# A change to a kernel

A Trainium2 kernel in Tile. Each change is traced through the code before it is run; then its result is given, and at the end why.

## The inputs

From the reference program:

~~~python
D_MODEL = 1024
BATCH = 1
SEQ = 512
DEPTH = 1
DEC_BATCH = 8
DEC_SEQ = 8
PAST_LEN = 4096
PAGE_SIZE = 128
P_DIM = 256
H_A = 4
DH_A = 64
E_A = 2 * DH_A
H_R = 4
K_R = 128
V_R = 128
HGRN_CHUNK = 32
Q_BLOCK = 128
N_GROUPS = 4
EXPERTS_PER_GROUP = 4
N_EXPERTS = N_GROUPS * EXPERTS_PER_GROUP
TOP_K = 2
D_EXPERT = 256
ROPE_THETA = 10000.0
EPS = 1e-6
NEG_INF = -1e30
ATT_WIDTH = H_A * E_A
REC_WIDTH = H_R * V_R
IN_WIDTHS = (2 * H_A * DH_A, 2 * H_A * DH_A, H_A * E_A, H_R * K_R, H_R * K_R, H_R * V_R, H_R * V_R, D_MODEL, D_MODEL)
D_IN = sum(IN_WIDTHS)
kernel_name = 'diffattn_hgrn2_hmoe_hybrid_step'
~~~

The reference program's inputs, by name, type and shape:

~~~text
x_prompt: float32 [1, 512, 1024]
x_sample: float32 [8, 8, 1024]
p_prompt: float32 [1, 1, 512, 256]
p_sample: float32 [1, 8, 8, 256]
cache_k: float32 [1, 320, 128, 4, 2, 64]
cache_v: float32 [1, 320, 128, 4, 128]
state_hgrn: float32 [1, 8, 4, 128, 128]
page_table: int32 [8, 32]
g_mix: float32 [1, 1024]
w_in: float32 [1, 1024, 5632]
lam: float32 [1, 4, 64]
g_subln: float32 [1, 128]
lb_param: float32 [2, 512]
g_rec: float32 [1, 128]
w_branch_a: float32 [1, 512, 1024]
w_branch_r: float32 [1, 512, 1024]
w_out: float32 [1, 1024, 1024]
g_ffn: float32 [1, 1024]
w_route_group: float32 [1, 1024, 4]
b_route_group: float32 [1, 4]
w_route_expert: float32 [1, 1024, 16]
b_route_expert: float32 [1, 16]
w_exp_gate: float32 [1, 16, 1024, 256]
w_exp_up: float32 [1, 16, 1024, 256]
w_exp_down: float32 [1, 16, 256, 1024]
g_ple: float32 [1, 1024]
w_ple_gate: float32 [1, 1024, 1024]
w_ple: float32 [1, 256, 1024]
g_final: float32 [1024]
~~~

## The kernel

This version passes the check below. Parts that the changes do not touch are left out, as marked.

~~~python
from collections import defaultdict
from contextlib import ExitStack
import numpy as np
import concourse.bass as bass
import concourse.tile as tile
from concourse import mybir
F32 = mybir.dt.float32
F32R = mybir.dt.float32r
BF = mybir.dt.bfloat16
I32 = mybir.dt.int32
AF = mybir.ActivationFunctionType
ALU = mybir.AluOpType
AX = mybir.AxisListType
PSUM = bass.MemoryType.PSUM
D = 1024
SEQ = 512
NB = 8
T = 8
NT = SEQ + NB * T
HALF = NT // 2
PAST = 4096
PAGE = 128
NPG = PAST // PAGE
H = 4
DH = 64
E = 128
C = 32
EPS = 1e-6
NEG = -1e30
NE = 16
DE = 256
MAXOV = 8
NTL = NE + MAXOV
ISD = 0.125
LAM_INIT = 0.2
TOK = [(0, 128), (128, 128), (256, 128), (384, 128), (512, 64)]
def _consts():
    p = np.arange(128)
    c = {}
    pos = np.concatenate([np.arange(SEQ), np.tile(PAST + np.arange(T), NB)]).astype(np.float32)
# ... lines 41 to 43 left out
    c["sin"] = np.sin(ang) * np.where(p % 64 < 32, -1.0, 1.0)[:, None]
    c["ident"] = np.eye(128)
    c["causal"] = np.where(p[None, :] <= p[:, None], 0.0, NEG)
    s, t = p[:, None], p[None, :]
# ... lines 48 to 59 left out
    hh, low, tt = p // 32, p % 32 < 16, (p % 32) // 2
    c["emat"] = np.concatenate([np.arange(4)[:, None] == hh[None, :], np.zeros((124, 128))], 0)
    c["esel"] = (np.arange(4)[None, :] == hh[:, None]) & low[:, None]
    ht = np.arange(32)
# ... lines 64 to 75 left out
        c[f"rep{dh}"] = m
    return {k: np.asarray(v, np.float32) for k, v in c.items()}
CONST = _consts()
CA = ["cos", "sin"]
CR = ["rep0", "rep1"]
CC = ["upper", "lane128", "iota128"]
CB = [k for k in CONST if k not in CA + CR + CC]
COFF = {}
for _grp in (CA, CR, CC, CB):
    _o = 0
    for _k in _grp:
        COFF[_k] = (_o, CONST[_k].shape[1])
        _o += CONST[_k].shape[1]
ORDER = [("kv", h) for h in range(4)] + [("r", h) for h in range(4)]
def _in_cols():
    base = {"q": 0, "k": 512, "v": 1024, "qr": 1536, "fr": 2048, "ir": 2560, "gr": 3072, "ga": 3584, "gg": 4608}
    order = [("q", h) for h in range(4)]
    for x in ORDER:
        order += [("k", x[1]), ("v", x[1])] if x[0] == "kv" else [(w, x[1]) for w in ("fr", "qr", "ir", "gr")]
    order += [("gg", m) for m in range(8)] + [("ga", m) for m in range(8)]
    return order, [base[w] + j * 128 for w, j in order]
IN_ORDER, IN_COLS = _in_cols()
IN_AT = {x: i for i, x in enumerate(IN_ORDER)}
CHUNKS = [("in", i) for i in range(44)] + [("br", i) for i in range(8)] + [("out", i) for i in range(8)]
CH_AT = {x: i for i, x in enumerate(CHUNKS)}
SM = {}
_o = 0
for _k, _n in (("g_mix", 8), ("g_subln", 1), ("g_rec", 1), ("lb", 8), ("g_ffn", 8)):
    SM[_k] = (_o, _n)
    _o += _n
NSM = _o
def wkey(tl):
    return ("e", tl) if tl < NE else ("f", tl - NE)
def _morder():
    r = []
    for tl in range(NE):
        r += [wkey(tl) + (0,), wkey(tl) + (1,)] + ([wkey(tl - 1) + (2,)] if tl else [])
        if tl == 4:
            r.append(("pl",))
    return r + [wkey(NE - 1) + (2,)] + [wkey(NE) + (c,) for c in range(3)] + [("pg", c) for c in range(4)]
MORDER = _morder()
class Event:
    def __init__(self):
        self.t = None
class Lane:
    def __init__(self, gen, prio, t=0.0):
        self.gen, self.prio, self.t, self.wait, self.done, self.eng = gen, prio, t, None, Event(), None
def _free(ap):
    return int(np.prod(ap.shape[1:]))
class Engine:
    def __init__(self, k, eng, cost):
        self.k, self.eng, self.cost, self.clk = k, eng, cost, 0.0
    def __getattr__(self, name):
        f = getattr(self.eng, name)
        def g(*a, **kw):
            lane = self.k.lane
            if "dma" in name:
                out = kw.get("out", a[0] if a else None)
                d = self.k.dma
                d.clk = max(d.clk, lane.t, self.k.pe.clk) + int(np.prod(out.shape)) * 4 / 350e3
                lane.t, lane.eng = d.clk + 2.0, None
            else:
                hop = 0.0 if lane.eng is None else (0.0 if self is self.k.pe else 0.06) if lane.eng is self else 0.2
                self.clk = max(self.clk, lane.t + hop) + self.cost(name, a, kw)
                lane.t, lane.eng = self.clk, self
            return f(*a, **kw)
        return g
def _cost_pe(name, a, kw):
    out, lhs, rhs = a[0], a[1], a[2]
    if name == "transpose":
        return 0.109
    m, n = _free(lhs), _free(rhs)
    if rhs.dtype == F32R:
        return 0.212 if m > 64 and n <= 128 else n / 2400 + 0.003
    if rhs.dtype == F32:
        if m <= 32:
            return max(0.066, n / 2050)
        return n / 600 + 0.004 if n >= 128 or m <= 64 else 0.425
    return max(n / 2400, 0.03)
def _cost_dve(name, a, kw):
    n = _free(kw.get("in_", a[1]) if name.startswith("reduce") or name == "tensor_reduce" else a[0])
    return 0.07 + n * (0.00104 if name not in ("reciprocal", "tensor_tensor_scan") else 0.0021)
def _cost_act(name, a, kw):
    return 0.05 + _free(a[0]) * 0.00088 + (0.2 if "accum_out" in kw else 0.0)
class NC:
    pass
class Kern:
    def __init__(self, tc, a, o):
# ... lines 164 to 166 left out
        nc = self.nc = NC()
        nc.raw = r
        self.dma = Engine(self, None, None)
        nc.tensor = self.pe = Engine(self, r.tensor, _cost_pe)
# ... lines 171 to 174 left out
        self.lanes, self.lane = [], None
        self.cap, self.used = {}, {}
        self.sure, self.held = {"qkv": 2, "attn": 5, "hgrn": 3}, 0
    def spawn(self, gen, prio):
        l = Lane(gen, prio, self.lane.t if self.lane else 0.0)
        self.lanes.append(l)
        return l.done
    def run_lanes(self, until=None):
        while self.lanes if until is None else any(e.t is None for e in until):
            ok = [l for l in self.lanes if self.can(l)]
            if not ok:
                raise RuntimeError(f"lanes stuck: {[(l.gen.__name__, l.wait) for l in self.lanes]} {self.used}")
            now = [l for l in ok if l.t <= self.pe.clk]
            if now:
                l = min(now, key=lambda x: x.prio)
            else:
                l = min(ok, key=lambda x: x.t)
                self.pe.clk = l.t
            self.lane = l
# ... lines 194 to 200 left out
    def can(self, l):
        w = l.wait
        if w is None:
            return True
        if isinstance(w, Event):
            if w.t is None:
                return False
            l.t = max(l.t, w.t)
            l.wait = None
            return True
        return self.used[w[0]] + (w[1]() if callable(w[1]) else w[1]) <= self.cap[w[0]]
    def set(self, ev):
        ev.t = self.lane.t
    def free(self, tag, n=1):
        self.used[tag] -= n
        assert self.used[tag] >= 0
    def take(self, tag):
        self.used[tag] += 1
        assert self.used[tag] <= self.cap[tag], tag
    def pool(self, st, name, tags, **kw):
        p = st.enter_context(self.tc.tile_pool(name=name, bufs=1, **kw))
        for k, v in tags.items():
            self.cap[k], self.used[k] = v, 0
            self.pools[k] = p
    def tl(self, tag, shape, dt=F32):
        self.n += 1
        self.take(tag)
        return self.pools[tag].tile(list(shape), dt, name=f"{tag}_{self.n}", tag=tag, bufs=self.cap[tag])
    def f(self, dt=F32, w=NT):
        return self.tl("F", [128, w], dt)
    def t(self, pool, shape, dt=F32, tag=None):
        self.n += 1
        return pool.tile(list(shape), dt, name=f"{tag}_{self.n}", tag=tag)
    def small(self, shape, dt=F32, tag="sm"):
        self.n += 1
        w = int(np.prod(shape[1:]))
        return self.pS.tile(list(shape), dt, name=f"{tag}_{self.n}", tag=f"{tag}{w}", bufs=8 if tag == "sm" and w <= 16 else 4 if tag == "oh" else 1 if tag in ("al", "w", "wx", "d") else 2)
    def cb(self, k):
        o, n = COFF[k]
        return (self.constc if k in CC else self.constb)[:, o:o + n]
    def aside(self, f):
        t, eng = self.lane.t, self.lane.eng
        f()
        e, self.lane.t, self.lane.eng = self.lane.t + 0.2, t, eng
        return e
    def split(self, hi, lo, src):
        self.nc.scalar.copy(hi, src)
        self.nc.vector.tensor_tensor(lo, src, hi.bitcast(F32), op=ALU.subtract)
    def rsqrt(self, x, shape):
        nc = self.nc
        ti = self.small(shape, I32, "ni")
        y = self.small(shape, F32, "ny")
        tm = self.small(shape, F32, "nt")
        nc.vector.tensor_scalar(ti, x.bitcast(I32), 1, None, op0=ALU.logical_shift_right)
        nc.vector.tensor_scalar(y.bitcast(I32), ti, -1, 0x5F3759DF, op0=ALU.mult, op1=ALU.add)
        for _ in range(3):
            nc.vector.tensor_tensor(tm, x, y, op=ALU.mult)
            nc.vector.scalar_tensor_tensor(tm, tm, -0.5, y, op0=ALU.mult, op1=ALU.mult)
            nc.vector.scalar_tensor_tensor(y, tm, 1.5, y, op0=ALU.add, op1=ALU.mult)
        return y
    def rstd(self, ss, n, shape):
        x = self.small(shape, F32, "nx")
        self.nc.vector.tensor_scalar(x, ss, 1.0 / n, EPS, op0=ALU.mult, op1=ALU.add)
        return self.rsqrt(x, shape)
# ... lines 265 to 287 left out
        scr = self.small([128, DH])
# ... lines 289 to 301 left out
        lb = self.smalls[:, SM["lb"][0]:SM["lb"][0] + 8].rearrange("p (a h) -> p a h", a=2)
# ... lines 303 to 319 left out
        nc.vector.tensor_scalar(hg, self.smalls[:, SM["g_rec"][0]:SM["g_rec"][0] + 1], 0.5, None, op0=ALU.mult)
# ... lines 321 to 324 left out
        self.smalls = self.t(self.pK, [128, NSM], F32, "smalls")
# ... lines 326 to 344 left out
        self.lane.t = 0.0
        pss = self.tl("aux", [128, 8])
        def square(k):
            nc.scalar.activation(xr[k], xr[k], AF.Square)
        def add(k):
            nc.vector.tensor_tensor(xr[k - 1], xr[k - 1], xr[k], op=ALU.add)
# ... lines 351 to 356 left out
            def parts():
                nc.scalar.activation(h, xr[k], AF.Copy, scale=g)
                if k:
                    self.aside(lambda: square(k - 1))
                nc.vector.scalar_tensor_tensor(l, xr[k], g, h.bitcast(F32), op0=ALU.mult, op1=ALU.subtract)
                self.set(self.xev[k])
                if k and k % 2 == 0:
                    self.aside(lambda: add(k - 1))
# ... lines 365 to 367 left out
        self.lane.t = e
# ... lines 369 to 387 left out
            nc.vector.tensor_scalar(dg, self.cb("ident"), r[:, i:i + 1], None, op0=ALU.mult)
# ... lines 389 to 398 left out
    def lane_setup(self):
        yield self.cbev
        self.setup_pages()
        self.set(self.kvgo)
        yield self.rbev
        yield from self.setup_rest()
        self.set(self.setev)
    def issue_w(self, j):
        i, c = j // 2, slice(j % 2 * 512, j % 2 * 512 + 512)
        raw = self.tl("raw", [128, 512])
        src = self.a["w_" + CHUNKS[i][0]][CHUNKS[i][1]]
        e = self.aside(lambda: self.nc.sync.dma_start(raw, src[:, c]))
        self.wraw.append(raw)
        self.wrev[j].t = e
    def lane_wdma(self):
        nc = self.nc
        yield self.go
        for j in range(2, 120):
            yield ("raw", 1)
            self.issue_w(j)
            if j == 3:
                self.cosT, self.sinT = self.f(), self.f()
                nc.gpsimd.dma_start(self.cosT, self.a["consta"][:, 0])
                nc.gpsimd.dma_start(self.sinT, self.a["consta"][:, 1])
# ... lines 423 to 443 left out
        sl = [slice(0, HALF), slice(HALF, NT)]
        c = CH_AT["in", i]
        yield self.wev[2 * c]
        hi, lo = (x.rearrange("p (k c) -> p k c", k=8) for x in self.wsp[c])
# ... lines 448 to 479 left out
    def lane_late(self, i, z, a, b):
        yield self.rbev
        self.nc.vector.tensor_tensor(z[:, a:b], z[:, a:b], self.rb[:, a:b], op=ALU.mult)
        self.set(self.zev[i])
    def lane_main(self):
        for i in range(44):
            yield from self.in_proj(i)
        self.free("H", 8)
        yield from self.branches()
        yield from self.out_proj()
    def to_tok(self, z, tok, tail):
        nc = self.nc
        ident = self.cb("ident")
        yield ("aux", 2)
        p1, p2 = self.tl("aux", (128, 4, 128)), self.tl("aux", (128, 128))
        for i in range(4):
            nc.tensor.transpose(p1[:, i], z[:, i * 128:(i + 1) * 128], ident)
        nc.tensor.transpose(p2[:64], z[:, 512:], ident)
        nc.scalar.copy(tok, p1)
        nc.vector.tensor_copy(tail, p2[:64])
        self.free("aux", 2)
    def rope(self, x, c0, c1, sh):
        nc = self.nc
        rot = self.rot[:, :_free(x)]
        rv = rot if sh is None else rot.rearrange("p (h n) -> p h n", h=sh)
        tab = lambda t: t[:, c0:c1] if sh is None else t[:, None, c0:c1].to_broadcast([128, sh, c1 - c0])
        for i in range(4):
            j = i ^ 1
            nc.scalar.copy(rv[32 * i:32 * i + 32], x[32 * j:32 * j + 32])
        nc.vector.tensor_tensor(x, x, tab(self.cosT), op=ALU.mult)
        nc.vector.tensor_tensor(rv, rv, tab(self.sinT), op=ALU.mult)
        nc.vector.tensor_tensor(x, x, rv, op=ALU.add)
# ... lines 512 to 594 left out
    def lane_mid(self, waits, st):
# ... lines 596 to 600 left out
        self.pT = self.ctx.enter_context(self.tc.tile_pool(name="pT", bufs=1, side="right"))
# ... lines 602 to 638 left out
        nc.scalar.activation(s, s, AF.Exp, scale=ISD)
# ... lines 640 to 647 left out
        nc.tensor.transpose(pt, s, self.cb("ident"))
# ... lines 649 to 700 left out
            nc.tensor.matmul(pm, m1, self.cb("ident"), start=True, stop=True)
# ... lines 702 to 708 left out
            nc.tensor.matmul(pb, mb, self.cb("ident")[:4, :4], start=True, stop=True)
# ... lines 710 to 757 left out
    def lane_batches(self):
        yield self.newev
        yield self.setev
        for b in range(NB):
            yield self.accev[b]
            yield self.stev[4 * b + 3]
            yield from self.finish_batch(b)
            self.set(self.finev[b])
# ... lines 766 to 768 left out
        on = self.small([128, 128])
# ... lines 770 to 777 left out
        sm, sl = self.statm[:, b % 2], self.statl[:, b % 2]
# ... lines 779 to 784 left out
        nc.scalar.activation(al, al, AF.Exp, scale=ISD)
        yield
        w = self.small([4, 5, 16], F32, "w")
        nc.vector.tensor_tensor(w, al, sl, op=ALU.mult)
# ... lines 789 to 822 left out
            nc.tensor.transpose(p, yo, self.cb("ident"))
# ... lines 824 to 829 left out
    def hgrn_setup(self):
        nc = self.nc
        self.at = [self.t(self.pR, [128, 128], F32, f"at{i}") for i in range(2)]
        self.at8 = self.t(self.pR, [64, 64], F32, "at8")
        self.qem = self.t(self.pR, [128, NB, 32], F32, "qem")
        self.d1 = self.t(self.pR, [128, NT], F32, "d1")
        for x in (*self.at, self.at8, self.qem, self.d1):
            nc.gpsimd.memset(x, 0.0)
    def split_y(self, b, h):
        yield ("Hy", 1)
        hl = self.tl("Hy", [128, 2, NT], F32R)
        y = self.y[b, h]
        if b:
            self.split(hl[:, 0], hl[:, 1], y)
        else:
            self.split(hl[:, 0, :SEQ], hl[:, 1, :SEQ], y[:, :SEQ])
            self.split(hl[:, 0, SEQ:], hl[:, 1, SEQ:], self.yas[:, h])
        self.free("F")
        self.ysp[b, h] = hl
        self.set(self.yev[b, h])
    def branches(self):
        nc = self.nc
        sl = [slice(0, HALF), slice(HALF, NT)]
        self.mg = []
        for b in (1, 0):
            for m in range(8):
                i = CH_AT["br", (1 - b) * 4 + m // 2]
                yield self.wev[2 * i + 1]
                hi, lo = (x.rearrange("p (m k c) -> p m k c", m=2, k=4)[:, m % 2] for x in self.wsp[i])
                gr = self.z[28 + m]
                g = gr if b else self.z[36 + m]
                for n in range(2):
                    yield ("in", 1)
                    ps = self.tl("in", [128, 512])
                    for k in range(4):
                        yield self.yev[b, k]
                        yh, yl = self.ysp[b, k][:, 0], self.ysp[b, k][:, 1]
                        nc.tensor.matmul(ps[:, :HALF], hi[:, k], yh[:, sl[n]], start=k == 0, stop=False)
                        nc.tensor.matmul(ps[:, :HALF], hi[:, k], yl[:, sl[n]], start=False, stop=False)
                        nc.tensor.matmul(ps[:, :HALF], lo[:, k], yh[:, sl[n]], start=False, stop=k == 3)
                    self.aside(lambda: nc.vector.scalar_tensor_tensor(g[:, sl[n]], g[:, sl[n]], 1.0, ps[:, :HALF], op0=ALU.add, op1=ALU.mult))
                    self.free("in")
                if m % 2:
                    self.free("hi")
                    self.free("lo")
                if b == 0:
                    yield ("F", 2)
                    h, l = self.f(F32R), self.f(F32R)
                    def merge():
                        nc.vector.tensor_tensor(g, g, gr, op=ALU.add)
                        nc.scalar.activation(h, g, AF.Copy, scale=0.5)
                        nc.vector.scalar_tensor_tensor(l, g, 0.5, h.bitcast(F32), op0=ALU.mult, op1=ALU.subtract)
                    e = self.aside(merge)
                    self.free("F", 2)
                    self.mg.append((h, l))
            self.free("Hy", 4)
        self.lane.t = e
    def rows_setup(self):
        nc, a = self.nc, self.a
        W = self.tt
# ... lines 890 to 894 left out
        nc.gpsimd.dma_start(self.constc, a["constc"])
        g0 = SM["g_ffn"][0]
        nc.vector.tensor_tensor(wr, wr, self.smalls[:, g0:g0 + 8, None].to_broadcast([128, 8, 32]), op=ALU.mult)
        cbf = W("cbf", 2, 128, dt=BF)
        nc.vector.tensor_copy(cbf[:, 0], self.cb("upper"))
# ... lines 900 to 908 left out
        nc.vector.memset(self.lg[64:, 4], 0.0)
    def grow_load(self, i):
        g = self.tl("H", [128, D])
        e = self.aside(lambda: self.nc.sync.dma_start(g, self.a["grows"][i:i + 1, :].to_broadcast([128, D])))
        self.grow[i] = g
        return e
    def out_proj(self):
# ... lines 916 to 921 left out
        yield ("H", 1)
        self.grow_load(0)
        self.rows_setup()
        for j in range(2):
# ... lines 926 to 941 left out
            self.free("Hy", 6)
            self.free("hi")
            self.free("lo")
        self.free("F", 16)
    def lane_route(self, i):
# ... lines 947 to 949 left out
        for j in range(2):
# ... lines 951 to 954 left out
            hT.append(self.f(w=512))
            self.aside(lambda: nc.scalar.activation(hT[j][:n], xs, AF.Square, accum_out=self.ssq[:n, i, j:j + 1]))
            yield ("aux", 1)
            p = self.tl("aux", (128, 4, 128))
            for k in range(4):
                nc.tensor.transpose(p[:, k, :n], xs[:, k * 128:k * 128 + 128], self.cb("ident")[:n, :n])
            nc.scalar.copy(hT[j].rearrange("p (k t) -> p k t", k=4)[:, :, :n], p[:, :, :n])
            self.free("aux")
        t = self.lane.t
        ss = self.small([128, 1], F32, "ssr")[:n]
        nc.vector.tensor_tensor(ss, self.ssq[:n, i, 0:1], self.ssq[:n, i, 1:2], op=ALU.add)
        r = self.rstd(ss, D, [n, 1])
        t, self.lane.t = self.lane.t, t
        yield ("aux", 1)
        pl = self.tl("aux", (128, 32))
        for k in range(8):
            nc.tensor.matmul(pl[:n], hT[k // 4][:, (k % 4) * 128:(k % 4) * 128 + n], self.wr[:, k], start=k == 0, stop=k == 7)
        self.lane.t = max(self.lane.t, t)
        yield
        nc.vector.scalar_tensor_tensor(self.lg[:n, i], pl[:n], r, self.brow[:n], op0=ALU.mult, op1=ALU.add)
        self.free("aux")
        self.free("F", 2)
        self.set(self.lgev[i])
        yield ("H", 1)
        hf = self.tl("H", [128, D])
        def end():
            nc.vector.scalar_tensor_tensor(hf[:n], x1[:n], r, self.grow[0][:n], op0=ALU.mult, op1=ALU.mult)
            nc.sync.dma_start(self.hf_d[t0:t0 + n, :], hf[:n])
        self.aside(end)
        self.free("H")
        self.routed += 1
        if self.routed == 5:
            self.free("H")
    def lane_mdma(self):
        a = self.a
        yield self.midev
        for key in MORDER[:-4]:
            if key == ("pl",):
                yield from self.mload(key, a["w_pl"].rearrange("p k n -> p (k n)"))
            elif key[0] == "e":
                _, e, c = key
                yield from self.mload(key, a["w_gu"][e, c] if c < 2 else a["w_dn"][e])
            elif key[2] == 0:
                yield self.ovev
                yield from self.lane_further(0)
        for c in range(4):
            yield from self.mload(("pg", c), a["w_pg"][c])
    def lane_msplit(self, keys):
        for key in keys:
            yield self.mrev[key + (0,)]
            yield ("mw", 2)
            hi, lo = self.tl("mw", [128, 2048], F32R), self.tl("mw", [128, 2048], F32R)
            for c in range(2):
                yield self.mrev[key + (c,)]
                sl = slice(c * 1024, c * 1024 + 1024)
                self.split(hi[:, sl], lo[:, sl], self.mraw[key + (c,)])
                self.free("mr")
            self.mw[key] = (hi, lo)
            self.set(self.mwev[key])
    def lane_mx(self, tiles):
        nc = self.nc
        yield self.slev
        for tl in tiles:
            if tl == NE:
                yield self.slev2
            yield ("X", 1)
            x = self.tl("X", [128, D])
            nc.gpsimd.indirect_dma_start(out=x, out_offset=None, in_=self.hf_d,
                                         in_offset=bass.IndirectOffsetOnAxis(ap=self.slots[:, tl:tl + 1], axis=0))
            self.xg[tl] = x
            self.set(self.xgev[tl])
            self.lane.t -= 1.5
    def lane_mt(self, tiles):
        nc = self.nc
        for tl in tiles:
            yield self.xgev[tl]
            yield ("xs", 1)
            x = self.xg[tl]
            xs = self.tl("xs", [128, 2, 8, 128], F32R)
            for g in range(2):
                yield ("tp", 1)
                p = self.tl("tp", (128, 4, 128))
                for k in range(4):
                    c0 = (4 * g + k) * 128
                    nc.tensor.transpose(p[:, k], x[:, c0:c0 + 128], self.cb("ident"))
                self.split(xs[:, 0, 4 * g:4 * g + 4], xs[:, 1, 4 * g:4 * g + 4], p)
                self.free("tp")
            self.free("X")
            self.xs[tl] = xs
            self.set(self.xsev[tl])
    def lane_gu(self, tiles):
        nc = self.nc
        for tl in tiles:
# ... lines 1048 to 1066 left out
            def act():
                nc.scalar.activation(hid[:, 0], ps[:, :DE], AF.Tanh, scale=0.5)
                nc.vector.scalar_tensor_tensor(hid[:, 0], hid[:, 0], 1.0, ps[:, :DE], op0=ALU.add, op1=ALU.mult)
                nc.vector.scalar_tensor_tensor(hid[:, 1], hid[:, 0], 0.5, ps[:, DE:], op0=ALU.mult, op1=ALU.mult)
# ... lines 1071 to 1074 left out
    def lane_dn(self, tiles):
        nc = self.nc
        for tl in tiles:
# ... lines 1078 to 1082 left out
            for k in range(2):
                nc.tensor.transpose(p[:, k], hid[:, k * 128:k * 128 + 128], self.cb("ident"))
            yield ("hs", 1)
            hs = self.tl("hs", [128, 2, 2, 128], F32R)
            self.split(hs[:, 0], hs[:, 1], p)
            self.free("tp")
            self.free("hd")
# ... lines 1090 to 1092 left out
            for c in range(2):
                yield ("dn", 1)
                ps = self.tl("dn", [128, 512])
                for k in range(2):
# ... lines 1097 to 1099 left out
                    nc.tensor.matmul(ps, hs[:, 1, k], wh, start=False, stop=k == 1)
                t = self.aside(lambda: (nc.scalar.copy if c else nc.vector.tensor_copy)(y[:, c * 512:c * 512 + 512], ps))
                self.free("dn")
            self.free("mw", 2)
# ... lines 1104 to 1108 left out
        self.lane.t = t
    def moe_lanes(self, tiles, x=True):
        if x:
            self.spawn(self.lane_mx(tiles), 1)
        self.spawn(self.lane_mt(tiles), 2)
        self.spawn(self.lane_gu(tiles), 4)
        return self.spawn(self.lane_dn(tiles), 3)
    def lane_further(self, j):
        a = self.a
        e = self.nc.raw.values_load(self.ovx[0:1, j:j + 1], engines=[mybir.EngineType.SP], min_val=0, max_val=NE - 1)
        for c in range(3):
            src = a["w_gu"][bass.ds(e, 1), c] if c < 2 else a["w_dn"][bass.ds(e, 1)]
            yield from self.mload(("f", j, c), src.rearrange("o p n -> (o p) n"))
    def lane_ple_input(self):
        nc, a = self.nc, self.a
        yield ("H", 3)
        rp = self.tl("H", [128, 2, NT])
        hi, lo = self.tl("H", [128, 2, NT], F32R), self.tl("H", [128, 2, NT], F32R)
        nc.sync.dma_start(rp, a["pT"])
        yield
        self.split(hi, lo, rp)
        yield self.mwev[("pl",)]
        ws = [x.rearrange("p (k n) -> p k n", k=2) for x in self.mw[("pl",)]]
        for i, (t0, n) in enumerate(TOK):
            o = self.tl("po", [128, D])
            for j in range(2):
                yield ("dn", 1)
                ps = self.tl("dn", [128, 512])
                sl = slice(j * 512, j * 512 + 512)
                for k in range(2):
                    nc.tensor.matmul(ps[:n], hi[:, k, t0:t0 + n], ws[0][:, k, sl], start=k == 0, stop=False)
                    nc.tensor.matmul(ps[:n], hi[:, k, t0:t0 + n], ws[1][:, k, sl], start=False, stop=False)
                    nc.tensor.matmul(ps[:n], lo[:, k, t0:t0 + n], ws[0][:, k, sl], start=False, stop=k == 1)
                self.aside(lambda: nc.scalar.copy(o[:n, sl], ps[:n]))
                self.free("dn")
            self.pw.append(o)
        self.free("H", 3)
        self.free("mw", 2)
    def lane_finish(self, i):
        nc = self.nc
        t0, n = TOK[i]
        x, pw = self.x1[i], self.pw[i]
        ys = []
        yield ("R", 2)
        for c in range(2):
            y = self.tl("R", [128, D])
            nc.gpsimd.indirect_dma_start(out=y[:n], out_offset=None, in_=self.y_d,
                                         in_offset=bass.IndirectOffsetOnAxis(ap=self.rows[:n, c * 5 + i:c * 5 + i + 1], axis=0))
            self.lane.t -= 1.5
            ys.append(y)
        self.lane.t += 1.5
        yield
        for c in range(2):
            nc.vector.scalar_tensor_tensor(x[:n], ys[c][:n], self.wt[:n, i, c:c + 1], x[:n], op0=ALU.mult, op1=ALU.add)
        hp = ys[0]
        ss = self.small([128, 1])[:n]
        nc.scalar.activation(ys[1][:n], x[:n], AF.Square, accum_out=ss)
        self.free("R")
        yield
        r = self.rstd(ss, D, [n, 1])
        nc.vector.scalar_tensor_tensor(hp[:n], x[:n], r, self.grow[1][:n], op0=ALU.mult, op1=ALU.mult)
        yield ("xs", 1)
        xs = self.tl("xs", [128, 2, 8, 128], F32R)
        for g in range(2):
            yield ("tp", 1)
            p = self.tl("tp", (128, 4, 128))
            for k in range(4):
                c0 = (4 * g + k) * 128
                nc.tensor.transpose(p[:, k, :n], hp[:n, c0:c0 + 128], self.cb("ident")[:n, :n])
            self.split(xs[:, 0, 4 * g:4 * g + 4, :n], xs[:, 1, 4 * g:4 * g + 4, :n], p[:, :, :n])
            self.free("tp")
        th = ys[0]
        s2 = self.small([128, 2], F32, "s2")[:n]
        e = 0.0
        for j in range(2):
            yield ("gu", 1)
            ps = self.tl("gu", [128, 512])
            for k in range(8):
                if k % 2 == 0:
                    yield self.mwev["pg", k // 2]
                wh, wl = (w[:, (k % 2) * 1024 + j * 512:(k % 2) * 1024 + j * 512 + 512] for w in self.mw["pg", k // 2])
                nc.tensor.matmul(ps[:n], xs[:, 0, k, :n], wh, start=k == 0, stop=False)
                nc.tensor.matmul(ps[:n], xs[:, 0, k, :n], wl, start=False, stop=False)
                nc.tensor.matmul(ps[:n], xs[:, 1, k, :n], wh, start=False, stop=k == 7)
            sl = slice(j * 512, j * 512 + 512)
            def act():
                nc.scalar.activation(th[:n, sl], ps[:n], AF.Tanh, scale=0.5)
                nc.vector.scalar_tensor_tensor(th[:n, sl], th[:n, sl], 1.0, pw[:n, sl], op0=ALU.add, op1=ALU.mult)
                nc.vector.scalar_tensor_tensor(x[:n, sl], th[:n, sl], 0.5, x[:n, sl], op0=ALU.mult, op1=ALU.add)
                nc.scalar.activation(th[:n, sl], x[:n, sl], AF.Square, accum_out=s2[:, j:j + 1])
            e = self.aside(act)
            self.free("gu")
        self.free("xs")
        self.lane.t = e
        yield
        nc.vector.tensor_tensor(s2[:, 0:1], s2[:, 0:1], s2[:, 1:2], op=ALU.add)
        r = self.rstd(s2[:, 0:1], D, [n, 1])
        nc.vector.scalar_tensor_tensor(th[:n], x[:n], r, self.grow[2][:n], op0=ALU.mult, op1=ALU.mult)
        self.aside(lambda: nc.sync.dma_start(self.o["y"][t0:t0 + n, :], th[:n]))
        self.free("R")
    def run(self):
        tc, nc = self.tc, self.nc
        EV = lambda n: [Event() for _ in range(n)]
        self.pools = {}
        self.go, self.kvgo, self.rbev, self.qev, self.newev, self.slev, self.slev2, self.ovev, self.kvend = EV(9)
        self.xev, self.wrev, self.wev, self.zev, self.kev, self.vev = EV(8), EV(120), EV(120), EV(44), EV(32), EV(32)
        self.xev1, self.hev, self.accev, self.finev, self.ptev, self.stev = EV(10), EV(4), EV(NB), EV(NB), EV(4 * NB), EV(4 * NB)
        self.cbev, self.midev, self.setev = EV(3)
        self.lgev = EV(5)
        self.pev, self.pc, self.hpev, self.hp, self.y = EV(16), [], EV(4), {}, {}
        self.wraw, self.wsp, self.z, self.ks, self.vs_ = [], [], {}, [], []
        self.yev, self.ysp = {(b, h): Event() for b in range(2) for h in range(4)}, {}
        self.grow, self.x1, self.routed = {}, [], 0
        self.mrev, self.mwev = defaultdict(Event), defaultdict(Event)
        self.mraw, self.mw, self.xg, self.xs, self.hid, self.pw = {}, {}, {}, {}, {}, []
        self.xgev, self.xsev, self.hidev = EV(NTL), EV(NTL), EV(NTL)
        with ExitStack() as ctx:
            self.ctx = ctx
            ctx.enter_context(tc.manual_schedule())
            one = lambda st, name, **k: st.enter_context(tc.tile_pool(name=name, bufs=1, **k))
            self.pK, self.pS = one(ctx, "pK"), one(ctx, "pS")
            dram = one(ctx, "dr", space=bass.MemoryType.DRAM)
            self.hf_d = dram.tile([NT, D], F32, name="hf_d")
            self.y_d = dram.tile([NTL * 128, D], F32, name="y_d")
            self.pool(ctx, "pH", {"H": 8}, side="right")
            with ExitStack() as c1:
                self.c1 = c1
                self.pool(c1, "psA", {"in": 2, "sc": 1, "acc": 1, "ms": 1, "aux": 3}, space=PSUM)
                self.pJ = one(c1, "pJ")
                self.pool(c1, "pA", {"F": 23, "raw": 3, "hi": 2, "lo": 2})
                ck = ExitStack()
                self.pR, self.pQ = one(ck, "pR"), one(ck, "pQ")
# ... lines 1241 to 1247 left out
                for k, (g, w) in enumerate(lanes):
                    e = self.spawn(g, k)
                    alls.append(e)
                    if w:
                        ends.append(e)
                alls.append(self.spawn(self.lane_mid(ends, ck), 8))
                self.spawn(self.lane_mdma(), 0)
                self.run_lanes(alls)
            with ExitStack() as c2:
# ... lines 1257 to 1259 left out
                tiles = list(range(NE + 1))
                self.spawn(self.lane_mx(tiles), 1)
                self.run_lanes(self.xgev[:2])
                self.further()
                self.pool(c2, "pM", {"mw": 8, "xs": 2, "po": 5})
                c3 = ExitStack()
                self.pool(c3, "pN", {"hd": 2, "hs": 2, "Yo": 2})
                self.spawn(self.lane_msplit(MORDER), 0)
                moe = self.moe_lanes(tiles, False)
                ple = self.spawn(self.lane_ple_input(), 5)
                self.spawn(self.lane_tail([ple, moe], c3), 0)
                self.run_lanes()
    def more(self, n, who=None):
        return ("F", lambda: n + sum(v for k, v in self.sure.items() if k != who))
    def lane_pv(self):
        nc = self.nc
        for h in range(4):
            ss = self.small([128, 4], F32, "pss")
            for qb in range(4):
                yield self.pev[4 * h + qb]
# ... lines 1280 to 1288 left out
                for kb in range(qb + 1):
                    nc.tensor.transpose(pt[:, kb], p[:, kb * 128:kb * 128 + 128], self.cb("ident"))
                self.used["p0"] -= 1
                nc.scalar.copy(pts[:, :n], pt[:, :qb + 1].rearrange("p k t -> p (k t)"))
# ... lines 1293 to 1298 left out
                def end():
                    scr = self.small([128, 128])
                    nc.scalar.copy(y[:, qb * 128:qb * 128 + 128], po)
                    nc.scalar.activation(scr, y[:, qb * 128:qb * 128 + 128], AF.Square, accum_out=ss[:, qb:qb + 1])
                if qb < 3:
                    self.aside(end)
                else:
                    end()
                self.free("aux")
# ... lines 1308 to 1310 left out
            yield
            r = self.rstd(ss, E, [128, 4])
            for qb in range(4):
                nc.vector.tensor_scalar(y[:, qb * 128:qb * 128 + 128], y[:, qb * 128:qb * 128 + 128], r[:, qb:qb + 1], 1.0 - LAM_INIT, op0=ALU.mult, op1=ALU.mult)
            yield ("aux", 1)
            pt = self.tl("aux", [128, 512])
            for qb in range(4):
                nc.tensor.transpose(pt[:, qb * 128:qb * 128 + 128], y[:, qb * 128:qb * 128 + 128], self.cb("ident"))
            self.aside(lambda: nc.vector.tensor_scalar(y[:, :SEQ], pt, self.gsub, None, op0=ALU.mult))
            self.free("aux")
            self.y[0, h] = y
    def lane_hprep(self):
# ... lines 1323 to 1325 left out
        fc = self.fc
        chunks = ((slice(0, SEQ), C, SEQ // C), (slice(SEQ, NT), T, NB))
        for h in range(4):
            i0 = IN_AT["fr", h]
# ... lines 1330 to 1335 left out
            f, kk, w1 = self.f(), self.f(), self.f()
            nc.scalar.activation(z, z, AF.Tanh, scale=0.5)
            nc.vector.tensor_scalar(f, z, col(1), col(0), op0=ALU.mult, op1=ALU.add)
            nc.vector.tensor_scalar(kk, z, col(2), col(3), op0=ALU.mult, op1=ALU.add)
# ... lines 1340 to 1370 left out
    def lane_hblocks(self):
        nc = self.nc
        for h in range(4):
# ... lines 1374 to 1470 left out
            for i in range(4):
                nc.tensor.transpose(p1[:, i * 128:i * 128 + 128], y[:, i * 128:i * 128 + 128], self.cb("ident"))
            nc.tensor.transpose(p2, ys[:64], self.cb("ident")[:64, :64])
            def end():
                nc.vector.scalar_tensor_tensor(z[:, :SEQ], p1, self.hgrec, z[:, :SEQ], op0=ALU.mult, op1=ALU.mult)
                nc.vector.scalar_tensor_tensor(z[:, SEQ:], p2, self.hgrec, z[:, SEQ:], op0=ALU.mult, op1=ALU.mult)
# ... lines 1477 to 1480 left out
            self.held -= 1
            if self.held == 0 and h < 3:
                self.sure["hgrn"] = 3
    def tt(self, tag, *shape, dt=F32):
        return self.t(self.pT, [128, *shape], dt, tag)
    def lane_dispatch(self):
        nc, W = self.nc, self.tt
        V = nc.vector
# ... lines 1489 to 1493 left out
        def argmax(v, oh, tag):
            m, eq, ix = W(tag, 5), W("eq", 5, 4), W("ix", 5)
            V.reduce_max(m, v, axis=AX.X)
            V.tensor_tensor(eq, v, bc(m[:, :, None], 5, 4), op=ALU.is_ge)
            V.scalar_tensor_tensor(eq, eq, -64.0, bc(self.io64[:, None, :], 5, 4), op0=ALU.mult, op1=ALU.add)
            V.tensor_reduce(ix, eq, axis=AX.X, op=ALU.min)
            V.tensor_tensor(oh, bc(io16[:, None, :4], 5, 4), bc(ix[:, :, None], 5, 4), op=ALU.is_equal)
            return m
# ... lines 1502 to 1522 left out
        R, r = W("R", 2, 5, 16), W("r", 10)
        V.tensor_tensor(R, oh, bc(pr[:, None], 2, 5, 16), op=ALU.mult)
        self.free("aux")
        V.reduce_sum(r, R.rearrange("p c i e -> p (c i) e"), axis=AX.X)
        s4, q, rr, q0 = W("s4", 10, 4), W("q", 10), W("rr", 10), W("q0", 10)
        V.tensor_tensor(s4, bc(self.thr[:, None, :], 10, 4), bc(r[:, :, None], 10, 4), op=ALU.is_le)
        V.reduce_sum(q, s4, axis=AX.X)
        V.scalar_tensor_tensor(rr, q, -128.0, r, op0=ALU.mult, op1=ALU.add)
        V.tensor_scalar(q0, q, 0.0, None, op0=ALU.is_equal)
        ohf = oh.rearrange("p c i e -> p (c i) e")
        ohq, rhs, am = W("ohq", 10, 16), W("rhs", 10, 2, 16, dt=BF), W("am", 10, 128, dt=BF)
        lane, tidx = self.cb("lane128"), self.tidx.rearrange("p c i -> p (c i)")
# ... lines 1535 to 1542 left out
        self.slots = self.t(self.pK, [128, NTL], I32, "slots")
        lo = W("lo", 16)
        V.tensor_copy(lo, pi[:, 0:16])
        V.scalar_tensor_tensor(self.slots[:, 0:16], pi[:, 16:32], 128.0, lo, op0=ALU.mult, op1=ALU.add)
        self.free("aux")
        self.set(self.slev)
# ... lines 1549 to 1559 left out
        V.tensor_tensor_scan(inc, z16, nov, 0.0, op0=ALU.mult, op1=ALU.add)
        V.tensor_tensor(ovb, inc, nov, op=ALU.subtract)
        ge, lt = W("ge", MAXOV, 16), W("lt", MAXOV, 16)
        io8 = bc(io16[:, :MAXOV, None], MAXOV, 16)
# ... lines 1564 to 1593 left out
        V.reduce_sum(ex, R.rearrange("p c i e -> p (c i) e"), axis=AX.X)
        V.scalar_tensor_tensor(x, ex, 16.0, o, op0=ALU.subtract, op1=ALU.subtract)
        V.tensor_tensor(x, x, q0, op=ALU.mult)
        V.tensor_tensor(x, x, o, op=ALU.add)
        V.tensor_scalar(x, x, 16.0, 128.0, op0=ALU.add, op1=ALU.mult)
        self.rows = self.t(self.pK, [128, 10], I32, "rows")
        V.tensor_tensor(self.rows, x, rr, op=ALU.add)
        eg, se, d, wt = W("eg", 5, 4), W("se", 5), W("d", 5), self.t(self.pK, [128, 5, 2], F32, "wt")
        V.tensor_tensor(eg, lg[:, :, 0:4], bc(gm[:, :, None], 5, 4), op=ALU.subtract)
        V.tensor_tensor(d, v2, v1, op=ALU.subtract)
        nc.scalar.activation(eg, eg, AF.Exp)
        nc.scalar.activation(d, d, AF.Exp)
        yield
        V.reduce_sum(se, eg, axis=AX.X)
        V.scalar_tensor_tensor(se, d, 1.0, se, op0=ALU.add, op1=ALU.mult)
        V.reciprocal(wt[:, :, 0], se)
        V.tensor_tensor(wt[:, :, 1], wt[:, :, 0], d, op=ALU.mult)
        self.wt = wt
    def mload(self, key, src):
        for c in range(2):
            yield ("mr", 1)
            raw = self.tl("mr", [128, 1024])
            t = self.aside(lambda: self.nc.sync.dma_start(raw, src[:, c * 1024:c * 1024 + 1024]))
            self.mraw[key + (c,)] = raw
            self.mrev[key + (c,)].t = t
    def lane_tail(self, moe, st):
        yield moe[0]
        for i in (1, 2):
            yield ("H", 1)
            self.grow_load(i)
        yield moe[1]
        st.close()
        self.pool(self.c2, "pE", {"R": 4})
        for i in range(5):
            self.spawn(self.lane_finish(i), 1 + i)
    def further(self):
        nc, tc = self.nc, self.tc
        keep = self.lanes, dict(self.cap), dict(self.used), dict(self.pools)
        self.lanes = []
        with ExitStack() as st:
            self.pool(st, "pO", {"mr": 6, "mw": 6, "X": 1, "xs": 1, "hd": 1, "hs": 1, "Yo": 1})
            nov = nc.raw.values_load(self.ovx[0:1, MAXOV:MAXOV + 1], min_val=0, max_val=MAXOV)
            with ExitStack() as si:
                for j in range(1, MAXOV):
                    si.enter_context(tc.If(nov > j))
                    self.spawn(self.lane_further(j), 0)
                    self.spawn(self.lane_msplit([("f", j, c) for c in range(3)]), 0)
                    self.moe_lanes([NE + j])
                    self.run_lanes()
        self.lanes, self.cap, self.used, self.pools = keep
def host(inputs):
    x = {k: np.asarray(v) for k, v in inputs.items()}
    f = lambda v: np.ascontiguousarray(v)
    part = lambda w: f(w.reshape(-1, 128, w.shape[-1]).transpose(1, 0, 2))
    r = {}
    xt = np.concatenate([x["x_prompt"].reshape(SEQ, D), x["x_sample"].reshape(NB * T, D)], 0)
    r["xtok"] = f(xt)
    r["xT"] = part(xt.T)
    p = np.concatenate([x["p_prompt"].reshape(SEQ, -1), x["p_sample"].reshape(NB * T, -1)], 0)
    r["pT"] = part(p.T)
    w = x["w_in"][0].reshape(8, 128, -1)
    r["w_in"] = f(np.stack([w[:, :, c:c + 128].transpose(1, 0, 2).reshape(128, 1024) for c in IN_COLS]))
    kc = x["cache_k"][0].reshape(-1, 32, 4, H, 2, 2, 32)
    r["kc"] = f(kc.transpose(0, 4, 6, 5, 3, 2, 1).reshape(-1, 1024))
    r["vc"] = f(x["cache_v"][0].reshape(-1, 2048))
    r["page_table"] = f(x["page_table"])
    r["state"] = f(x["state_hgrn"][0].transpose(2, 1, 0, 3))
    r["lam"] = f(x["lam"][0])
    lb = x["lb_param"].reshape(2, 4, 128).transpose(2, 0, 1).reshape(128, 8)
    r["smalls"] = f(np.concatenate([x["g_mix"][0].reshape(8, 128).T, x["g_subln"][0][:, None], x["g_rec"][0][:, None], lb, x["g_ffn"][0].reshape(8, 128).T], 1))
    r["grows"] = f(np.stack([x["g_ffn"][0], x["g_ple"][0], x["g_final"]]))
    r["b_r"] = f(np.concatenate([x["b_route_group"][0], x["b_route_expert"][0], np.zeros(12, np.float32)]))
    wr = np.concatenate([x["w_route_group"][0], x["w_route_expert"][0], np.zeros((D, 12), np.float32)], 1)
    r["w_r"] = part(wr)
    wb = np.stack([x["w_branch_r"][0], x["w_branch_a"][0]]).reshape(2, 4, 128, 4, 2, 128)
    r["w_br"] = f(wb.transpose(0, 3, 2, 4, 1, 5).reshape(8, 128, 1024))
    wo = x["w_out"][0].reshape(4, 2, 128, 2, 512)
    r["w_out"] = f(wo.transpose(3, 0, 2, 1, 4).reshape(8, 128, 1024))
    gu = np.concatenate([x["w_exp_gate"][0], x["w_exp_up"][0]], -1)
    r["w_gu"] = f(gu.reshape(NE, 2, 4, 128, 512).transpose(0, 1, 3, 2, 4).reshape(NE, 2, 128, 2048))
    r["w_dn"] = f(x["w_exp_down"][0].reshape(NE, 2, 128, D).transpose(0, 2, 1, 3).reshape(NE, 128, 2048))
    r["w_pg"] = f(x["w_ple_gate"][0].reshape(4, 2, 128, D).transpose(0, 2, 1, 3).reshape(4, 128, 2048))
    r["w_pl"] = part(x["w_ple"][0])
    r["consta"] = f(np.stack([CONST[k] for k in CA], 1))
    r["constr"] = f(np.concatenate([CONST[k] for k in CR], 1))
    r["constc"] = f(np.concatenate([CONST[k] for k in CC], 1))
    r["constb"] = f(np.concatenate([CONST[k] for k in CB], 1))
    return r
OUTS = {"y": (NT, D), "k": (NT, 512), "v": (NT, 512), "sp": (128, 4, 128), "ss": (128, 4, NB, 128)}
def unpack(r):
    s = lambda v: np.ascontiguousarray(v)
    return (s(r["y"][:SEQ].reshape(1, SEQ, D)), s(r["y"][SEQ:].reshape(NB, T, D)),
            s(r["k"][:SEQ].reshape(1, 1, SEQ, H, 2, DH)), s(r["v"][:SEQ].reshape(1, 1, SEQ, H, E)),
            s(r["sp"].transpose(1, 0, 2)[None, None]),
            s(r["k"][SEQ:].reshape(1, NB, T, H, 2, DH)), s(r["v"][SEQ:].reshape(1, NB, T, H, E)),
            s(r["ss"].transpose(2, 1, 0, 3)[None]))
def kernel(**inputs):
    import concourse.bacc as _bacc
    from concourse.bass_utils import run_bass_kernel_spmd as _run
    arrays = host(inputs)
    nc = _bacc.Bacc("TRN2", target_bir_lowering=False, num_devices=1)
    a = {k: nc.dram_tensor(f"in_{k}", v.shape, mybir.dt.from_np(v.dtype), kind="ExternalInput").ap() for k, v in arrays.items()}
    o = {k: nc.dram_tensor(f"out_{k}", v, F32, kind="ExternalOutput").ap() for k, v in OUTS.items()}
    with tile.TileContext(nc) as tc:
        Kern(tc, a, o).run()
    r = _run(nc, [{f"in_{k}": v for k, v in arrays.items()}], core_ids=[0]).results[0]
    return unpack({k: r[f"out_{k}"] for k in OUTS})
~~~

## The check

Each version is built for the chip and then run in the instruction-level simulator with its race detector on. The run must end, and the outputs must be finite and agree with the reference within bounds. A version can fail by a data race, a semaphore race, a deadlock, NaN or inf, wrong values, a read of memory that it has not written, or a refusal by the build. The simulator fills memory that was never written with NaN and refuses most reads of bytes that still belong to an earlier tile. Tile gives a tile its slot at its first write; tiles of one tag take their slots in the order in which the code first writes them, while other ready work may be reordered; a deadlock over slots is found when the kernel is built. The race detector takes semaphore waits and drains, with what follows from them, as order. Queue order serves between TensorE's matmuls and transposes, except in the row-tile case below; on another engine it does not order a compute instruction's write after an earlier compute instruction's read, whatever the distance. It also counts as data races, when nothing orders them, two engines on one PSUM bank and 32-partition quadrant, reads included; two matmuls from different row tiles of one tiling mode into one bank and quadrant; and two Pool instructions in which different Q7 cores both read or both write the same 16 partitions, the cores being counted from each operand's start partition. A wait on an engine's compute instruction covers its earlier compute instructions. Most reads of SBUF or PSUM bytes last written under another tensor's name are refused, padding included.

## Change 1, to the kernel above

~~~diff
--- before.py
+++ after.py
@@ -100,7 +100,7 @@
 CH_AT = {x: i for i, x in enumerate(CHUNKS)}
 SM = {}
 _o = 0
-for _k, _n in (("g_mix", 8), ("g_subln", 1), ("g_rec", 1), ("lb", 8), ("g_ffn", 8)):
+for _k, _n in (("g_mix", 8), ("g_subln", 1), ("g_rec", 1), ("lb", 8), ("g_ffn", 8), ("g_ple", 8)):
     SM[_k] = (_o, _n)
     _o += _n
 NSM = _o
@@ -1000,6 +1000,7 @@
         for c in range(4):
             yield from self.mload(("pg", c), a["w_pg"][c])
     def lane_msplit(self, keys):
+        nc = self.nc
         for key in keys:
             yield self.mrev[key + (0,)]
             yield ("mw", 2)
@@ -1007,7 +1008,13 @@
             for c in range(2):
                 yield self.mrev[key + (c,)]
                 sl = slice(c * 1024, c * 1024 + 1024)
-                self.split(hi[:, sl], lo[:, sl], self.mraw[key + (c,)])
+                raw = self.mraw[key + (c,)]
+                if key[0] == "pg":
+                    g = self.smalls[:, SM["g_ple"][0] + 2 * key[1] + c:][:, 0:1]
+                    nc.scalar.activation(hi[:, sl], raw, AF.Copy, scale=g)
+                    nc.vector.scalar_tensor_tensor(lo[:, sl], raw, g, hi[:, sl].bitcast(F32), op0=ALU.mult, op1=ALU.subtract)
+                else:
+                    self.split(hi[:, sl], lo[:, sl], raw)
                 self.free("mr")
             self.mw[key] = (hi, lo)
             self.set(self.mwev[key])
@@ -1144,68 +1151,70 @@
             self.pw.append(o)
         self.free("H", 3)
         self.free("mw", 2)
-    def lane_finish(self, i):
+    def lane_finish(self, i, tag):
         nc = self.nc
         t0, n = TOK[i]
         x, pw = self.x1[i], self.pw[i]
         ys = []
-        yield ("R", 2)
+        yield (tag, 2)
         for c in range(2):
-            y = self.tl("R", [128, D])
+            y = self.tl(tag, [128, D])
             nc.gpsimd.indirect_dma_start(out=y[:n], out_offset=None, in_=self.y_d,
                                          in_offset=bass.IndirectOffsetOnAxis(ap=self.rows[:n, c * 5 + i:c * 5 + i + 1], axis=0))
             self.lane.t -= 1.5
             ys.append(y)
         self.lane.t += 1.5
-        yield
-        for c in range(2):
-            nc.vector.scalar_tensor_tensor(x[:n], ys[c][:n], self.wt[:n, i, c:c + 1], x[:n], op0=ALU.mult, op1=ALU.add)
-        hp = ys[0]
-        ss = self.small([128, 1])[:n]
-        nc.scalar.activation(ys[1][:n], x[:n], AF.Square, accum_out=ss)
-        self.free("R")
-        yield
-        r = self.rstd(ss, D, [n, 1])
-        nc.vector.scalar_tensor_tensor(hp[:n], x[:n], r, self.grow[1][:n], op0=ALU.mult, op1=ALU.mult)
         yield ("xs", 1)
         xs = self.tl("xs", [128, 2, 8, 128], F32R)
+        th, scr = ys
+        ss = self.small([128, 4], F32, "s4")[:n]
         for g in range(2):
+            sl = slice(g * 512, g * 512 + 512)
+            for c in range(2):
+                nc.vector.scalar_tensor_tensor(x[:n, sl], ys[c][:n, sl], self.wt[:n, i, c:c + 1], x[:n, sl], op0=ALU.mult, op1=ALU.add)
+            self.aside(lambda: nc.scalar.activation(scr[:n, sl], x[:n, sl], AF.Square, accum_out=ss[:, g:g + 1]))
             yield ("tp", 1)
             p = self.tl("tp", (128, 4, 128))
             for k in range(4):
                 c0 = (4 * g + k) * 128
-                nc.tensor.transpose(p[:, k, :n], hp[:n, c0:c0 + 128], self.cb("ident")[:n, :n])
+                nc.tensor.transpose(p[:, k, :n], x[:n, c0:c0 + 128], self.cb("ident")[:n, :n])
             self.split(xs[:, 0, 4 * g:4 * g + 4, :n], xs[:, 1, 4 * g:4 * g + 4, :n], p[:, :, :n])
             self.free("tp")
-        th = ys[0]
-        s2 = self.small([128, 2], F32, "s2")[:n]
-        e = 0.0
+        self.free(tag)
+        def rstd():
+            nc.vector.tensor_tensor(ss[:, 0:1], ss[:, 0:1], ss[:, 1:2], op=ALU.add)
+            r = self.rstd(ss[:, 0:1], D, [n, 1])
+            nc.vector.tensor_scalar(ss[:, 1:2], r, 0.5, None, op0=ALU.mult)
+        er = None
         for j in range(2):
             yield ("gu", 1)
             ps = self.tl("gu", [128, 512])
             for k in range(8):
                 if k % 2 == 0:
                     yield self.mwev["pg", k // 2]
+                if k == 4 and j == 0:
+                    er = self.aside(rstd)
                 wh, wl = (w[:, (k % 2) * 1024 + j * 512:(k % 2) * 1024 + j * 512 + 512] for w in self.mw["pg", k // 2])
                 nc.tensor.matmul(ps[:n], xs[:, 0, k, :n], wh, start=k == 0, stop=False)
                 nc.tensor.matmul(ps[:n], xs[:, 0, k, :n], wl, start=False, stop=False)
                 nc.tensor.matmul(ps[:n], xs[:, 1, k, :n], wh, start=False, stop=k == 7)
             sl = slice(j * 512, j * 512 + 512)
             def act():
-                nc.scalar.activation(th[:n, sl], ps[:n], AF.Tanh, scale=0.5)
+                nc.scalar.activation(th[:n, sl], ps[:n], AF.Tanh, scale=ss[:, 1:2])
                 nc.vector.scalar_tensor_tensor(th[:n, sl], th[:n, sl], 1.0, pw[:n, sl], op0=ALU.add, op1=ALU.mult)
                 nc.vector.scalar_tensor_tensor(x[:n, sl], th[:n, sl], 0.5, x[:n, sl], op0=ALU.mult, op1=ALU.add)
-                nc.scalar.activation(th[:n, sl], x[:n, sl], AF.Square, accum_out=s2[:, j:j + 1])
+                nc.scalar.activation(th[:n, sl], x[:n, sl], AF.Square, accum_out=ss[:, 2 + j:3 + j])
+            self.lane.t = max(self.lane.t, er)
             e = self.aside(act)
             self.free("gu")
         self.free("xs")
         self.lane.t = e
         yield
-        nc.vector.tensor_tensor(s2[:, 0:1], s2[:, 0:1], s2[:, 1:2], op=ALU.add)
-        r = self.rstd(s2[:, 0:1], D, [n, 1])
-        nc.vector.scalar_tensor_tensor(th[:n], x[:n], r, self.grow[2][:n], op0=ALU.mult, op1=ALU.mult)
+        nc.vector.tensor_tensor(ss[:, 2:3], ss[:, 2:3], ss[:, 3:4], op=ALU.add)
+        r = self.rstd(ss[:, 2:3], D, [n, 1])
+        nc.vector.scalar_tensor_tensor(th[:n], x[:n], r, self.grow[1][:n], op0=ALU.mult, op1=ALU.mult)
         self.aside(lambda: nc.sync.dma_start(self.o["y"][t0:t0 + n, :], th[:n]))
-        self.free("R")
+        self.free(tag)
     def run(self):
         tc, nc = self.tc, self.nc
         EV = lambda n: [Event() for _ in range(n)]
@@ -1618,14 +1627,13 @@
             self.mrev[key + (c,)].t = t
     def lane_tail(self, moe, st):
         yield moe[0]
-        for i in (1, 2):
-            yield ("H", 1)
-            self.grow_load(i)
+        yield ("H", 1)
+        self.grow_load(1)
         yield moe[1]
         st.close()
         self.pool(self.c2, "pE", {"R": 4})
         for i in range(5):
-            self.spawn(self.lane_finish(i), 1 + i)
+            self.spawn(self.lane_finish(i, "mr" if i < 3 else "R"), 1 + i)
     def further(self):
         nc, tc = self.nc, self.tc
         keep = self.lanes, dict(self.cap), dict(self.used), dict(self.pools)
@@ -1660,8 +1668,8 @@
     r["state"] = f(x["state_hgrn"][0].transpose(2, 1, 0, 3))
     r["lam"] = f(x["lam"][0])
     lb = x["lb_param"].reshape(2, 4, 128).transpose(2, 0, 1).reshape(128, 8)
-    r["smalls"] = f(np.concatenate([x["g_mix"][0].reshape(8, 128).T, x["g_subln"][0][:, None], x["g_rec"][0][:, None], lb, x["g_ffn"][0].reshape(8, 128).T], 1))
-    r["grows"] = f(np.stack([x["g_ffn"][0], x["g_ple"][0], x["g_final"]]))
+    r["smalls"] = f(np.concatenate([x["g_mix"][0].reshape(8, 128).T, x["g_subln"][0][:, None], x["g_rec"][0][:, None], lb, x["g_ffn"][0].reshape(8, 128).T, x["g_ple"][0].reshape(8, 128).T], 1))
+    r["grows"] = f(np.stack([x["g_ffn"][0], x["g_final"]]))
     r["b_r"] = f(np.concatenate([x["b_route_group"][0], x["b_route_expert"][0], np.zeros(12, np.float32)]))
     wr = np.concatenate([x["w_route_group"][0], x["w_route_expert"][0], np.zeros((D, 12), np.float32)], 1)
     r["w_r"] = part(wr)
~~~

### Trace

1. The diff, in order.
   - `SM` gains `("g_ple", 8)`, so `NSM` goes from 26 to 34. The `smalls` tile and its host array both grow by 8 columns.
   - `lane_msplit`: for `pg` keys, `hi` and `lo` are written from `raw` times a `[128,1]` column of `self.smalls`.
   - `lane_finish(i, tag)`: gather tiles come from tag `mr` or `R`. The first norm moves behind the matmul, into the Tanh scale. One tile `ss` `[128,4]`, made by `small(..., "s4")`, replaces the old `ss` and `s2`. `hp` disappears, and PE transposes `x` itself.
   - The final multiply uses `self.grow[1]`.
   - `lane_tail` loads one gain row instead of two and passes tags: lanes 0 to 2 use `mr`, lanes 3 and 4 use `R`.
   - `host`: `smalls` gains `g_ple`, and `grows` becomes `g_ffn, g_final`.

2. Offsets: `g_mix` 0, `g_subln` 8, `g_rec` 9, `lb` 10, `g_ffn` 18, `g_ple` 26. The host concatenates in that order, giving 8+1+1+8+8+8 = 34. Earlier offsets do not move. The load into `smalls` is in left-out lines of the start code, and its tile uses `NSM`.

3. Is the gain column the right one? `w_pg` is reshaped `(4, 2, 128, D)`, so key `("pg", q)`, half `c`, holds rows `(2q+c)*128+p`. The new slice starts at `26 + 2*key[1] + c`. First: q=0, c=0 gives 26. Middle: q=2, c=1 gives 31. Last: q=3, c=1 gives 33, the last column. `g_ple` is stored as `reshape(8,128).T`, so column 2q+c at partition p is the right gain. The Trainium skill, on "ScalarE: Activation LUTs", allows a per-partition scale operand, and `lo = raw*g - hi` matches the passing `parts()` form. `key[0]` is valid for `("pl",)`, `("e",...)` and `("f",...)`.

4. Is the deferred norm algebraically the same? Before, matmul inputs were `x*r*g_ple` and Tanh used 0.5. Now `g_ple` sits in the weights and `ss[:,1:2] = 0.5*r` is the Tanh scale, so Tanh receives `0.5*r*ps`. `ss[:,0:1]` sums columns 0 and 1 before column 1 is overwritten. Columns 2 and 3 take the final squares. All four columns are written before being read. `er` is set at j=0, k=4, before either `max(self.lane.t, er)`. The local `rstd` does not shadow `self.rstd`.

5. Does `scr` clobber data still needed? For g=0, both `ys` halves 0:512 are read before Square writes `scr[:n, 0:512]`. For g=1 the other half is used. `th` is first overwritten in `act`, after its gather values were consumed. PE transposes of `x` precede the later update in `act`, and Tile tracks that write after read. `self.free(tag)` follows the last emitted access to `scr`. This closes.

6. `grow`: index 0 is still `g_ffn`; index 1 is now row 1, `g_final`, loaded after `yield ("H", 1)`. No surviving line names `grow[2]`. Closed.

7. Can `mr` starve the `pg` loads that the finish lanes themselves await? `mr` tiles are `[128,1024]`, the same shape as the gather tiles. The capacity is in left-out lines. `lane_mdma` and the main `lane_msplit` have priority 0, against 1 to 5 for the finish lanes. With `mw` at 8, pg0 to pg3 need exactly 8 once the experts and `pl` have freed theirs, which `moe[1]` and `moe[0]` imply for everything else. The loading lane's clock is not moved forward by its `aside` loads, so it goes first whenever a slot is free. No starvation follows from printed lines.

8. The slots of `ss`. `small` gives `bufs=8 if tag == "sm" and w <= 16 ... else 2`. Tag `"s4"` with w=4 becomes `s44` with `bufs=2`. Unlike `mr`, `xs` or `gu`, this tag has no counter in `used`, so no lane waits for it. Five lanes each make one. Its first write is now the g=0 Square with `accum_out=ss[:, 0:1]`, directly after `xs` is taken. Its last read is the final norm, after `self.free("xs")`, `self.lane.t = e` and a `yield`. Can a third `ss` be first written while two are unfinished?

9. `xs` has capacity 2, so at most two lanes are between taking and freeing it. However, `xs` is freed before the lane's tail. The lane then sleeps until `e`, after Tanh (about 0.5), two vector ops (about 0.6 each) and a Square (about 0.7), with hops roughly 2.5 µs later. `run_lanes` picks the lowest priority number among lanes with `l.t <= self.pe.clk`; a lane parked on `("xs", 1)` has an old `t`, so it is ready at once.

10. Hand run.
    - Lanes 0 and 1 take `xs` and `ss` slots 0 and 1.
    - Suppose lane 1 is ready for matmuls when lane 0 ends. Its priority keeps PE for about 5 µs per `j` (24 matmuls near 0.216), and lane 0's tail is emitted meanwhile. Lane 2 then finds slot 0 finished.
    - When lane 1 ends, both `xs` are free. Lane 2 emits its two vector ops and Square, and its `t` moves ahead of `pe.clk`.
    - Lane 3, parked on `xs` and backed by its own `R` tiles, runs at the same `pe.clk`. Its Square first-writes the fourth `ss`.
    - Lane 1's tail, at its `e`, is not emitted yet. The fourth `ss` needs slot 1, which lane 1 will still read; slot 0 belongs to lane 2, which is live.
    - If instead lane 1 still has transposes and splits to do when lane 0 ends, lane 2 gets in during those gaps, and the third `ss` meets lane 0's unread tile.

11. Did the earlier version meet this? There `s2` also had two buffers, but its first write was in `act`, after a whole `j` of matmuls. By then the earlier lane's tail had been emitted. Its first-norm `ss` had tag `sm`, eight buffers. The move to one `ss`, written at the start and read at the end, creates the overlap.

12. What does the overlap do? The waiting Square cannot receive a slot until lane 1's `tensor_tensor` and final scaling on `ss` have run, and these come later in the written order. `run` enters `tc.manual_schedule()`, whose name points to emission order being kept. If that order is kept, the blocked Square holds later ScalarE work. If a `split` for lane 2 lands on VectorE before lane 1's tail, it waits on a ScalarE copy behind that Square, and the cycle is complete. If the tail is emitted first, the engine cycle is absent. A builder that reorders could escape. The finding is a likely slot deadlock, though not one certain on every schedule.

13. Remaining operands: `ss[:, 1:2]` is sliced to `[:n]`, matching `ps[:n]` for n=64. PSUM use is unchanged in shape. `pE` keeps four `R` tiles, enough for lanes 3 and 4.

14. Weighing: arithmetic, indices and initialisation close. The one open fault is `s44` with two buffers against lanes whose `ss` lifetimes overlap beyond the `xs` limit. The forecast is a slot deadlock found when the kernel is built. The chance of a pass rests on the builder placing the older lane's tail ahead of the waiting Square.

Verdict before the run: it deadlocks (chance of passing: 33 in 100).

### Result

The version deadlocked.

~~~text
DeadlockException: Deadlock detected!
Tile s4_2294_12917 (needed by I-12920, InstActivation from kernel.py::141) is waiting for a slot of tag 's44' of pool 'pS' (bufs=2); all of that tag's slots are held by s4_2277_12790, s4_2282_12809.
If the tiles on a line above must be live at the same time, raise bufs= for their tag or give some of them another tag.
  line 1705, in kernel: with tile.TileContext(nc) as tc:
~~~

## Trying a fix

Step 8 found it: `s4_2294` is a third `ss`, refused because `s4_2277` and `s4_2282` hold both slots of `s44` in `pS` (bufs=2), with the overlap of steps 9 to 12. The tag needs one slot for each of the five `lane_finish` lanes.

~~~diff
--- before.py
+++ after.py
@@ -235,5 +235,5 @@
         self.n += 1
         w = int(np.prod(shape[1:]))
-        return self.pS.tile(list(shape), dt, name=f"{tag}_{self.n}", tag=f"{tag}{w}", bufs=8 if tag == "sm" and w <= 16 else 4 if tag == "oh" else 1 if tag in ("al", "w", "wx", "d") else 2)
+        return self.pS.tile(list(shape), dt, name=f"{tag}_{self.n}", tag=f"{tag}{w}", bufs=8 if tag == "sm" and w <= 16 else 5 if tag == "s4" else 4 if tag == "oh" else 1 if tag in ("al", "w", "wx", "d") else 2)
     def cb(self, k):
         o, n = COFF[k]
~~~

Five lanes each make one `ss`, so five slots mean no first write waits for an older lane. The emitted order stays as it was. `pS` gains three slots of 16 bytes per partition before padding, while the two slots of `s2` are gone. The `rstd` tiles of `lane_finish` are made and consumed without a yield between. What remains is a fault hidden behind the deadlock, likely in the shared `mr` tiles if anywhere; a pass is likelier. Chance of passing: 85 in 100.

The patched version passed the check.

The run confirms that five slots for `s4` end the deadlock and that nothing hidden fails the check; the patched version was not run on a chip. The patch cures the fault and gives up only three small slots, no part of the change. One wording is too strong: "needs one slot for each" is a bound that suffices, not a proven minimum.

## Why change 1 failed

The deciding rule is that of `tc.manual_schedule()`: each engine issues its instructions in the order in which the code writes them, so a first write that waits for a slot holds up everything written after it on its engine, and the build deadlocks if the slot's release depends on that work. A release written later is not by itself a deadlock; here the build came to the third first write with both slots still held, and found no way on.

Before the change, the first-norm `ss` used tag `sm` with eight buffers, and `s2`, also two-buffered, was first written only in `act`.

On a chip. The build stops while the instructions are being ordered, so no program exists and nothing reaches a chip.

The trace in hindsight. The forecast was right; steps 8 to 10 decided it. Step 9 is false on its figure: "with hops roughly 2.5 µs later". The printed costs alone give 0.50 + 0.60 + 0.60 + 0.70 = 2.4, and hops of 0.2, 0.2, 0.06 and 0.2 plus the 0.2 of `aside` make about 3.3 uncontested; the longer gap only favours the overlap.

Step 10's main run ended on a fourth `ss`, with lanes 1 and 2 as holders. Lane 1 would then have made at least eight tiles (two `tp`, two `gu`, four in `rstd`) before lane 2's `ss`, but the holders' numbers leave room for four. The alternative, a third meeting lane 0's unread tile, fits the message better, though the lanes are not named. Step 12's engine cycle through a `split` was a guess that the message neither shows nor excludes, and its doubt that a builder "could escape" is settled.

The load of `smalls` in step 2 and the `mr` capacity in step 7 rested on left-out lines, and so did the hand run of step 10, since part of `run_lanes` is left out. The patched version bears out the gain columns, the deferred norm and the `mr` supply within the check.

To carry over. When a change makes a tile live longer, as when short-lived tiles are merged into one, compare its tag's `bufs` with the lanes that can hold it at once, and check whether the counted resource that limits them is freed before its last read.
